# A change to a kernel

A Trainium2 kernel in raw Bass. Each change is traced through the code before it is run; then its result is given, and at the end why.

## The inputs

From the reference program:

~~~python
D_MODEL = 1024
BATCH = 1
SEQ = 512
DEPTH = 2
CHUNK = 64
N_MIXERS = 2
HEAD_DIM_GDN = 128
N_HEADS_GDN = D_MODEL // HEAD_DIM_GDN
GDN_DIM = N_HEADS_GDN * HEAD_DIM_GDN
CONV_K = 4
HEAD_DIM_FOX = 64
N_HEADS_FOX = D_MODEL // HEAD_DIM_FOX
FOX_DIM = N_HEADS_FOX * HEAD_DIM_FOX
Q_BLOCK = 128
N_GROUPS = 4
EXPERTS_PER_GROUP = 8
TOP_K = 2
D_EXPERT = D_MODEL // 4
EPS = 1e-6
kernel_name = 'hybrid_gdn_fox_hmoe_adaln'
_drawn_inputs = setup_inputs
def setup_inputs(seed: int = 0) -> dict:
    key = jax.random.key(seed)
    ks = jax.random.split(key, 24)
    nrm = lambda k, shape, s: jax.random.normal(k, shape, jnp.float32) * s
    n_a = (DEPTH + 1) // N_MIXERS
    n_b = DEPTH // N_MIXERS
    gdn_in = 4 * GDN_DIM + 2 * N_HEADS_GDN
    fox_in = 4 * FOX_DIM + N_HEADS_FOX
    dt = jnp.exp(jax.random.uniform(ks[7], (n_a, N_HEADS_GDN), jnp.float32,
                                    minval=math.log(1e-3), maxval=math.log(1e-1)))
    return {
        'x': nrm(ks[0], (BATCH, SEQ, D_MODEL), 1.0),
        'c': nrm(ks[1], (BATCH, D_MODEL), 1.0),
        'ada_w': nrm(ks[2], (DEPTH, D_MODEL, 6 * D_MODEL), 0.5 * D_MODEL ** -0.5),
        'ada_b': nrm(ks[3], (DEPTH, 6 * D_MODEL), 0.02),
        'gdn_w_in': nrm(ks[4], (n_a, D_MODEL, gdn_in), D_MODEL ** -0.5),
        'gdn_conv': nrm(ks[5], (n_a, CONV_K, 3 * GDN_DIM), CONV_K ** -0.5),
        'gdn_a_log': jnp.log(jax.random.uniform(ks[6], (n_a, N_HEADS_GDN), jnp.float32, minval=1.0, maxval=16.0)),
        'gdn_dt_bias': dt + jnp.log(-jnp.expm1(-dt)),
        'gdn_norm': 1.0 + nrm(ks[8], (n_a, HEAD_DIM_GDN), 0.02),
        'gdn_w_out': nrm(ks[9], (n_a, GDN_DIM, D_MODEL), GDN_DIM ** -0.5),
        'fox_w_in': nrm(ks[10], (n_b, D_MODEL, fox_in), D_MODEL ** -0.5),
        'fox_b_f': 3.0 + nrm(ks[11], (n_b, N_HEADS_FOX), 0.5),
        'fox_q_norm': 1.0 + nrm(ks[12], (n_b, HEAD_DIM_FOX), 0.02),
        'fox_k_norm': 1.0 + nrm(ks[13], (n_b, HEAD_DIM_FOX), 0.02),
        'fox_w_out': nrm(ks[14], (n_b, FOX_DIM, D_MODEL), FOX_DIM ** -0.5),
        'moe_w_group': nrm(ks[15], (DEPTH, D_MODEL, N_GROUPS), D_MODEL ** -0.5),
        'moe_b_group': nrm(ks[16], (DEPTH, N_GROUPS), 0.01),
        'moe_w_router': nrm(ks[17], (DEPTH, D_MODEL, N_GROUPS * EXPERTS_PER_GROUP), D_MODEL ** -0.5),
        'moe_b_router': nrm(ks[18], (DEPTH, N_GROUPS * EXPERTS_PER_GROUP), 0.01),
        'moe_w_gate_up': nrm(ks[19], (DEPTH, N_GROUPS, EXPERTS_PER_GROUP, D_MODEL, 2 * D_EXPERT), D_MODEL ** -0.5),
        'moe_w_down': nrm(ks[20], (DEPTH, N_GROUPS, EXPERTS_PER_GROUP, D_EXPERT, D_MODEL), D_EXPERT ** -0.5),
        'final_norm': 1.0 + nrm(ks[21], (D_MODEL,), 0.02),
    }
def setup_inputs(seed=0):
    import zlib
    import numpy as np
    out = dict(_drawn_inputs(seed))
    spreads = {}
    factors = {'gdn_norm': 6.449,
     'fox_b_f': 21.624,
     'fox_q_norm': 33.433,
     'fox_k_norm': 30.823,
     'moe_b_group': 30.096,
     'moe_b_router': 26.563,
     'final_norm': 7.515}
    for name, (base, spread) in spreads.items():
        noise = np.random.default_rng([zlib.crc32(name.encode()), seed]).standard_normal(out[name].shape)
        drawn = base * np.exp(spread * noise) if base else spread * noise
        out[name] = __import__('jax').numpy.asarray(drawn.astype(out[name].dtype))
    for name, factor in factors.items():
        out[name] = (out[name] * factor).astype(out[name].dtype)
    return out
~~~

## The kernel

This version passes the check below. Parts that the changes do not touch are left out, as marked.

~~~python
from contextlib import ExitStack
import numpy as np
import concourse.bass as bass
from concourse import mybir
F32 = mybir.dt.float32
F32R = mybir.dt.float32r
I32 = mybir.dt.int32
ALU = mybir.AluOpType
ACT = mybir.ActivationFunctionType
AX_X = mybir.AxisListType.X
P = 128
T, D = 512, 1024
NT, KD = T // P, D // P
H = 8
NG, EPG = 4, 8
NE = NG * EPG
DE = 256
CONV = 4
LEVELS = 7
EPS = 1e-6
ADA_W = 256
ADA_FIRST = 8
ADA_PER_HEAD = 5
ADA_LEVELS = (1, 4, 6)
PIECES = ((), (0, 1), (2,), (3,), (4, 5), (6,), (7,))
NEG = -1e30
WO = 3 * NT
MIX_W = 64 * H // 2 + 16
MORE = 7
NO_ROW = 8192
GDN, FOX = 0, 1
def ds(i, n):
    return bass.ds(i, n)
class Link:
    def __init__(self, eng, sem, passed=None):
        self.eng, self.sem, self.base, self.k, self.passed = eng, sem, 0, 0, passed
    def __call__(self, ins):
        self.k += 1
        ins.then_inc(self.sem, 1)
        self.eng.wait_ge(self.sem, self.base + self.k)
        if self.passed is not None and not isinstance(self.base, int):
            self.eng.sem_inc(self.passed, 1)
    def enter(self, i, per):
        self.start, self.per = self.base + self.k, per
        self.base, self.k = i * per + self.start, 0
    def leave(self, n):
        assert self.k == self.per, f"links per iteration: {self.k}"
        self.base, self.k = self.start + n * self.per, 0
def after(eng, sem, n):
    if not isinstance(n, int) or n > 0:
        eng.wait_ge(sem, n)
def build(nc, x, c, ada_w, ada_b, gdn_w_in, gdn_conv, gdn_a_log, gdn_dt_bias, gdn_norm, gdn_w_out,
# ... lines 53 to 55 left out
    with ctx:
        def sb(name, shape, dt=F32):
            return ctx.enter_context(nc.sbuf_tensor(name, shape, dt))
        def sb_over(tensor_at, name, shape):
            return nc.alloc_sbuf_tensor_at(name, shape, F32R, offset=tensor_at)
        def sb_next():
            return -(-nc.sbuf_base // 32) * 32
        def sem(name):
            return ctx.enter_context(nc.semaphore(name))
        def sems(name, n):
            return [sem(f"{name}{i}") for i in range(n)]
        ada_rows = nc.dram_tensor("ada_rows", (2, 6 * D), F32, kind="Internal").ap()
        h_rows = [nc.dram_tensor(f"h_rows{i}", (T, D), F32, kind="Internal").ap() for i in range(2)]
        x_rows = nc.dram_tensor("x_rows", (T, D), F32, kind="Internal").ap()
        y_rows = [nc.dram_tensor(f"y_rows{i}", (2 * T, D), F32, kind="Internal").ap() for i in range(2)]
        x_at = sb_next()
        X = sb("X", [P, NT, D])
# ... lines 73 to 75 left out
        Wr = sb("Wr", [P, 4, KD, 512])
# ... lines 77 to 87 left out
        before = sb("before", [P, P])
# ... lines 89 to 111 left out
        AR = 33 * 512
        arena = sb("arena", [P, AR])
        class Carve:
            def __init__(self, at=0):
                self.at = at
            def __call__(self, *shape, dt=None):
                n = int(np.prod(shape))
                v = arena[:, self.at:self.at + n]
                self.at += n
                assert self.at <= AR, self.at
                if dt is not None:
                    v = v.bitcast(dt)
                if len(shape) == 2:
                    v = v.rearrange("p (a b) -> p a b", a=shape[0])
                if len(shape) == 3:
                    v = v.rearrange("p (a b c) -> p a b c", a=shape[0], b=shape[1])
                return v
        cv = Carve()
        OT = cv(KD, T)
# ... lines 131 to 136 left out
        def first_item(a):
            flat = Wr[:, 1:4].rearrange("p s k n -> p (s k n)")
            v = flat[:, a * 2048:(a + 1) * 2048] if a < 6 else Dr[:, a - 6, :]
            return v.rearrange("p (k n) -> p k n", k=KD)
# ... lines 141 to 153 left out
        S = cv(P)
# ... lines 155 to 160 left out
        vraw, eg, vS, sgate, on = cv(NT, P), cv(NT, P), cv(NT, P), cv(NT, P), cv(NT, P)
# ... lines 162 to 205 left out
        Y = [arena[:, a:a + NT * D].rearrange("p (n d) -> p n d", n=NT) for a in (0, 8 * D)]
        PS = [ctx.enter_context(nc.psum_tensor(f"PS{i}", [P, 512], F32)) for i in range(8)]
# ... lines 208 to 225 left out
        h_hi, h_lo = sem("h_hi"), sem("h_lo")
        w_hi, w_lo, w_lo_pool = sem("w_hi"), sem("w_lo"), sem("w_lo_pool")
        x_out, x_back = sem("x_out"), sem("x_back")
        proj_ps = sem("proj_ps")
# ... lines 230 to 253 left out
        STAGES = ("idx", "xt_ps", "xt", "gu_ps", "sg", "ac", "at_ps", "at", "dn_ps", "y")
        stage_n = lambda name, j: j * len(STAGES) + (STAGES.index(name) + 1)
        M = {n: sem(f"moe_{n}") for n in ("xt_ps", "xt_a", "xt_b", "gu_ps", "sg", "ac", "at_ps", "at", "dn_ps", "ya", "yb", "cp")}
# ... lines 257 to 259 left out
        MX = [{n: sem(f"more{i}_{n}") for n in ("w", "moved", "next", "stage")} for i in range(2)]
# ... lines 261 to 265 left out
        def _(sp):
            def load(dst, src, s):
                sp.dma_start(dst, src).then_inc(s, 16)
            def ada_load(a, layer, col, free_sem, free_n):
                slot = a % 2
                after(sp, free_sem, free_n)
                load(Dr[:, slot, :].rearrange("p (k n) -> p k n", k=KD), ada_v[layer, :, :, ds(col, ADA_W)], ada_in[slot])
                load(bias_row[0:1, slot, :], ada_b[layer:layer + 1, ds(col, ADA_W)], ada_in[slot])
            def section_loads(w, h, slot, s):
                for m in range(4):
                    load(Wr[:, slot, :, m * P:m * P + P],
                         w[0, :, m * D:(m + 1) * D].rearrange("(k p) n -> p k n", p=P)[:, :, ds(h * P, P)], s)
# ... lines 278 to 302 left out
            def expert_load(i, e, slot):
                load(Wr[:, slot], moe_w_gate_up[i].rearrange("g e (k p) n -> (g e) p k n", p=P)[ds(e, 1)]
                     .rearrange("a p k n -> p (a k) n"), moe_w[slot])
            def down_load(i, e, slot):
                load(Dr[:, slot, :].rearrange("p (k n) -> p k n", k=2),
                     moe_w_down[i].rearrange("g e (k p) n -> (g e) p k n", p=P)[ds(e, 1)]
                     .rearrange("a p k n -> p (a k) n"), moe_d[slot])
            def ada_of_head(d, par, between):
                for q in range(ADA_PER_HEAD):
                    if q == 2:
                        between()
                    a = par + q
                    layer, col = (0, (d * 2 + 8 + q) * ADA_W) if q < 2 else (1, (d * 3 + (q - 2)) * ADA_W)
                    n = d * ADA_PER_HEAD + q - 1
                    if isinstance(n, int) and n <= 0:
                        ada_load(a, layer, col, ada_ps, ADA_FIRST)
                    else:
                        ada_load(a, layer, col, ada_sum2, n)
            def head_load(h, slot):
                sp.wait_ge(proj_ps, (h - 1) * 4)
                section_loads(gdn_w_in, h, slot, mix_w[slot])
            def out_load(w, nh, slot, s):
                load(Wr[:, slot], w[0].rearrange("(k p) n -> p k n", p=P)[:, :, nh * 512:nh * 512 + 512], s)
            def after_projection(layer):
                sp.wait_ge((proj_ps, fpj_ps)[layer], 4 * H)
                out_load((gdn_w_out, fox_w_out)[layer], 1, 1, mix_w[1])
                if layer == 0:
                    load(X[:], x.rearrange("a (n p) d -> p (a n) d", p=P), x_back)
                else:
                    sp.wait_ge(x_out, 16 * NT)
                    load(X[:], x_rows.rearrange("(n p) d -> p n d", p=P), x_back)
                for e in range(2):
                    expert_load(layer, e, e + 2)
            def first_out_load():
                sp.wait_ge(proj_ps, 4 * 7)
                out_load(gdn_w_out, 0, 0, mix_w[0])
# ... lines 339 to 345 left out
            def sublayer_rows(layer):
                for s in range(2):
                    if layer == 0:
                        sp.wait_ge(ada_out[s], 8 * ADA_PER_HEAD * H)
                if layer == 1:
                    sp.wait_ge(wo_ok, WO)
                load(gateB[:], ada_rows[layer, 2 * D:3 * D].partition_broadcast(P), gate_in)
                sp.wait_ge(n_h, 4 * 2 * layer + 4)
                load(shiftB[:], ada_rows[layer, 3 * D:4 * D].partition_broadcast(P), bc_in)
                load(scaleB[:], ada_rows[layer, 4 * D:5 * D].partition_broadcast(P), bc_in)
            def experts(i):
                m = M
                B = i * NE
# ... lines 359 to 383 left out
                def item_load(dst, w, e):
                    load(dst, w[i].rearrange("g e (k p) n -> (g e) p k n", p=P)[ds(e, 1)]
                         .rearrange("a p k n -> p (a k) n"), xm["w"])
# ... lines 387 to 390 left out
                    item_load(Wr[:, 2], moe_w_gate_up, e)
                with sp.Else():
                    sp.nop()
                sp.wait_ge(m["dn_ps"], B + NE - 2)
                down_load(i, NE - 1, 1)
                sp.wait_ge(m["dn_ps"], B + NE - 1)
                with sp.If(n_x > 0):
                    e = sp.value_load(item_i[0:1, 0:1], min_val=0, max_val=NE - 1)
                    item_load(down_slot, moe_w_down, e)
                with sp.Else():
                    sp.nop()
                with sp.If(n_x > 1):
                    with sp.Fori(1, n_x) as j:
                        e = sp.value_load(item_i[0:1, ds(j, 1)], min_val=0, max_val=NE - 1)
                        sp.wait_ge(xm["next"], j + 1)
                        item_load(Wr[:, 2], moe_w_gate_up, e)
                        item_load(down_slot, moe_w_down, e)
                with sp.Else():
                    sp.nop()
                sp.nop()
            def combine_load(i):
                sp.wait_ge(M["done"], i + 1)
                for n in range(NT):
                    for k in range(2):
                        load(Y[k][:, n, :], y_rows[i][k * T + n * P:k * T + n * P + P, :], y_in[n])
            sublayer_rows(0)
            experts(0)
            def pair_load(p, slot, n):
                after(sp, fpj_ps, n * 4)
                section_loads(fox_w_in, p, slot, mix_w[slot])
            sp.wait_ge(n_h, 8)
            load(shiftB[:], ada_rows[1, 0:D].partition_broadcast(P), bc_in)
            load(scaleB[:], ada_rows[1, D:2 * D].partition_broadcast(P), bc_in)
            pair_load(0, 0, 0)
            combine_load(0)
            pair_load(1, 1, 0)
            for n in range(NT):
                sp.wait_ge(wo_ok, 2 * NT + n + 1)
                load(x_rows[n * P:n * P + P, :], X[:, n, :], x_out)
            with sp.Fori(0, 3) as j:
                for u in range(2):
                    pair_load(j * 2 + (2 + u), u, j * 2 + (1 + u))
            sp.wait_ge(fpj_ps, 4 * 7)
            out_load(fox_w_out, 0, 0, mix_w[0])
            after_projection(1)
            sublayer_rows(1)
            experts(1)
            sp.wait_ge(n_h, 16)
            load(shiftB[:], final_norm.partition_broadcast(P), bc_in)
            combine_load(1)
            for n in range(NT):
                sp.wait_ge(fin_ok, n + 1)
                load(out[0, n * P:n * P + P, :], X[:, n, :], fin_out)
            sp.wait_ge(fin_out, 16 * NT)
        @block.tensor
        def _(pe):
            mm = nc.tensor.matmul
            tr = nc.tensor.transpose
            def tile(ap, n):
                return ap[:, n * P:n * P + P]
            def norm_transposes(phase, n):
                pe.wait_ge(n_h, 4 * phase + n + 1)
                if n >= 2:
                    hT_ready(phase, n - 2)
                for k in range(KD):
                    last = tr(PS[2 + 2 * (n % 2) + k // 4][:, (k % 4) * P:(k % 4) * P + P],
                              hrow[n % 2][:, k * P:k * P + P], ident[:])
                last.then_inc(n_tr, 1)
            def hT_ready(phase, n):
                pe.wait_ge(n_ta, 4 * phase + n + 1)
                pe.wait_ge(n_tb, 4 * phase + n + 1)
            def narrow(phase, tiles, w, width):
                for n in tiles:
                    hT_ready(phase, n)
                    for k in range(KD):
                        last = mm(PS[6][:, n * width:(n + 1) * width], tile(hT[:, k, :], n), w[:, k, :],
                                  start=(k == 0), stop=(k == KD - 1))
                return last
            pe.wait_ge(consts, 3)
            pe.wait_ge(small_in, 16 * 11)
            tr(PS[0][:, 0:P], rows_in[:], ident[:]).then_inc(cols_ps, 1)
            pe.wait_ge(act_setup, 1)
            for a in range(ADA_FIRST):
                if a % 2 == 0:
                    pe.wait_ge(ada_first[a // 2], 32)
                if a >= 2:
                    pe.wait_ge(ada_rowok, a - 1)
                for k in range(KD):
                    mm(PS[2 + a % 2][:, 0:ADA_W], cact[:, k:k + 1].to_broadcast([P, P]), first_item(a)[:, k, :],
                       start=(k == 0), stop=False)
                mm(PS[2 + a % 2][:, 0:ADA_W], ones[0:1, :], bias_first[:, a * ADA_W:(a + 1) * ADA_W],
                   start=False, stop=True).then_inc(ada_ps, 1)
            for n in range(NT):
                norm_transposes(0, n)
                if n == 1:
                    pe.wait_ge(small2_in, 16 * 10)
                if n > 0:
                    narrow(0, [n - 1], abW, 2 * H)
            narrow(0, [NT - 1], abW, 2 * H).then_inc(decay_ps, 1)
            def mm3(out_ap, a_hi, a_lo, b_hi, b_lo, k):
                mm(out_ap, a_hi, b_hi, start=(k == 0), stop=False)
                mm(out_ap, a_hi, b_lo, start=False, stop=False)
                return mm(out_ap, a_lo, b_hi, start=False, stop=(k == KD - 1))
            def project(s, slot, a, b):
                for f in range(a, b):
                    m, k = f // KD, f % KD
                    if f == 0:
                        if isinstance(s, int) and s < 2:
                            pe.wait_ge(w_lo_pool, KD * (s + 1))
                        else:
                            pe.wait_ge(w_lo, (s - 1) * KD)
                    if m == 0 and isinstance(s, int) and s == 0:
                        pe.wait_ge(h_lo, k + 1)
                    if k == 0:
                        n = s * 4 + (m - 1)
                        after(pe, ev_pj, n)
                    last = mm3(PS[m % 2][:], Whi[:, slot * KD + k, m * P:m * P + P], Wlo[:, slot * KD + k, m * P:m * P + P],
                               hHi[:, k, :], hLo[:, k, :], k)
                    if k == KD - 1:
                        last.then_inc(proj_ps, 1)
            project(0, 0, 0, KD)
            pe.wait_ge(decay_dve, 2)
            mm(PS[5][:, 0:32], upto[:], la, start=True, stop=True)
            mm(PS[5][:, 32:64], ones[:], la, start=True, stop=True).then_inc(decay_ps, 1)
            def ada_item(d, q, par):
                pe.wait_ge(ada_sum2, d * 5 + (q + 1))
                if q == 0:
                    pe.wait_ge(kd_ok, d + 1)
                else:
                    pe.wait_ge(ada_rowok, d * 5 + (ADA_FIRST + q))
                mm(PS[2][0:1, 0:ADA_W], ones[:, 0:1], ada_acc[:, (par + q) % 2, :], start=True, stop=True).then_inc(ada_ps, 1)
            def delta(d, fill, par):
                pe.wait_ge(row_ok, d + 1)
                after(pe, ada_rowok, d * 5 + ADA_FIRST)
                after(pe, ro_ok, d)
                for n in range(NT):
                    mm(tile(PS[2], n), lah[:, 0, n:n + 1].to_broadcast([P, P]), upto[:], start=True, stop=True)
                for n in range(NT):
                    last = mm(tile(PS[3], n), lah[:, 1, n:n + 1].to_broadcast([P, P]), ident[:], start=True, stop=True)
                last.then_inc(gb_ps, 1)
                fill(0, 5)
                pe.wait_ge(sq_ok, d + 1)
                mm(PS[4][:], ones[:], sqk, start=True, stop=True).then_inc(ss_ps, 1)
                mm(PS[5][:], ones[:], sqq, start=True, stop=True).then_inc(ss_ps, 1)
                after(pe, s_ok, d * 3)
                for n in range(NT):
                    last = tr(tile(PS[6], n), tile(qkv[2], n), ident[:])
                last.then_inc(v_ps, 1)
                fill(5, 8)
                pe.wait_ge(hat_ok, d + 1)
                pe.wait_ge(egb_ok, d + 1)
                for n in range(NT):
                    last = tr(tile(PS[2], n), tile(khat, n), ident[:])
                last.then_inc(k_ps, 1)
                fill(8, 9)
                pe.wait_ge(kb_ok, d + 1)
                for n in range(NT):
                    last = mm(tile(PS[3], n), tile(khat, n), tile(kb, n), start=True, stop=True)
                last.then_inc(kk_ps, 1)
                for n in range(NT):
                    last = mm(tile(PS[4], n), tile(khat, n), tile(qhat, n), start=True, stop=True)
                last.then_inc(qk_ps, 1)
                fill(9, 11)
                pe.wait_ge(xt_ok, d + 1)
                for n in range(NT):
                    last = tr(tile(PS[5], n), tile(XiT, n), ident[:])
                last.then_inc(x1_ps, 1)
                fill(11, 13)
                for l in range(1, LEVELS):
                    lv = d * (2 * LEVELS - 3) + 2 * l
                    if l == 1:
                        pe.wait_ge(x1_ok, d + 1)
                        pe.wait_ge(qkt_ok, d + 1)
                    else:
                        pe.wait_ge(lv_ok, lv - 3)
                    pe.wait_ge(nt_ok, d * 6 + l)
                    for n in range(NT):
                        last = mm(tile(PS[4], n), tile(nt[l], n), tile(Xi, n), start=True, stop=True)
                    last.then_inc(p_ps, 1)
                    fill(12 + l, 13 + l)
                    if l in ADA_LEVELS:
                        ada_item(d, ADA_LEVELS.index(l), par)
                    if l > 1:
                        pe.wait_ge(lv_ok, lv - 2)
                    pe.wait_ge(p_ok, d * 6 + l)
                    if l < LEVELS - 1:
                        for n in range(NT):
                            last = mm(tile(PS[5], n), tile(XiT, n), tile(Pp, n), start=True, stop=True)
                        last.then_inc(lv_ps, 1)
                    for n in range(NT):
                        last = mm(tile(PS[6], n), tile(Pp, n), tile(XiT, n), start=True, stop=True)
                    last.then_inc(lv_ps, 1)
                fill(19, 20)
                pe.wait_ge(lv_ok, (d + 1) * (2 * LEVELS - 3))
                for n in range(NT):
                    last = mm(tile(PS[4], n), tile(kwn, n), tile(XiT, n), start=True, stop=True)
                last.then_inc(wt_ps, 1)
                for n in range(NT):
                    last = mm(PS[5][:, 0:P], tile(XiT, n), tile(vb, n), start=True, stop=(n == 0))
                    if n > 0:
                        if n == 1:
                            pe.wait_ge(wt_ok, d + 1)
                        pe.wait_ge(s_ok, d * 3 + n)
                        last = mm(PS[5][:, 0:P], tile(nWT, n), S, start=False, stop=True)
                    last.then_inc(vn_ps, 1)
                    if n == 2:
                        ada_item(d, 3, par)
                    fill(20 + 2 * n, 21 + 2 * n)
                    if n == 0:
                        after(pe, ot_ok, d)
                        pe.wait_ge(qg_ok, d + 1)
                    else:
                        mm(tile(PS[7], n), S, tile(qg, n), start=True, stop=False)
                    pe.wait_ge(vn_ok, d * 4 + (n + 1))
                    last = mm(tile(PS[7], n), vnew[:, n % 2, :], tile(qkT, n), start=(n == 0), stop=True)
                    if n < NT - 1:
                        last = mm(PS[6][:, 0:P], tile(kdec_k, n), vnew[:, n % 2, :], start=True, stop=True)
                        last.then_inc(s_ps, 1)
                    else:
                        last.then_inc(o_ps, 1)
                    fill(21 + 2 * n, 22 + 2 * n)
# ... lines 612 to 616 left out
            def out_part(layer, w_sem, ready, fills):
                def fill(a, b):
                    for f in range(2 * (KD - 1) * a // fills, 2 * (KD - 1) * b // fills):
                        u, k = f // (KD - 1), f % (KD - 1)
                        if f == 0:
                            pe.wait_ge(ready, H - 1)
                            pe.wait_ge(w_sem[0], (layer + 1) * MIX_W)
                            out_banks_free(layer)
                        mm(PS[u][:], tile(OT[:, k, :], u), Wr[:, 0, k, :], start=(k == 0), stop=False)
                return fill
            def out_banks_free(layer):
                pe.wait_ge(ev_pj if layer == 0 else fev, 4 * H)
            project(0, 0, KD, 4 * KD)
            def step(s, slot):
                delta(s - 1, lambda a, b: project(s, slot, a, b), 1 - slot)
# ... lines 632 to 655 left out
            def experts(i):
                m = M
                B = i * NE
# ... lines 659 to 664 left out
                def slot_products(b):
                    pe.wait_ge(r_pos, NT * i + b + 1)
                    place = place1 if b % 2 == 0 else place2
                    for u in range(2 * NT):
                        last = mm(PS[5][:, 256 + b * NE:256 + (b + 1) * NE], place[:, u, :], ohd[u // NT][:, u % NT, :],
                                  start=(u == 0), stop=(u == 2 * NT - 1))
                    last.then_inc(slots_ps, 1)
                slot_products(0)
                def turn(u, n_in):
                    pe.wait_ge(m["xg"][u], n_in + 4 * B)
                    for k in range(KD):
                        last = tr(PS[2 + k // 4][:, (k % 4) * P:(k % 4) * P + P], xg[u][:, k * P:k * P + P], ident[:])
                    last.then_inc(m["xt_ps"], 1)
                def gate_up(e, u, slot, w_n):
                    pe.wait_ge(m["xt_a"], e + (B + 1))
                    pe.wait_ge(m["xt_b"], e + (B + 1))
                    pe.wait_ge(moe_w[slot], w_n * 16 + 4 * B)
                    for k in range(KD):
                        last = mm(PS[u][:], xgT[u][:, k, :], Wr[:, slot, k, :], start=(k == 0), stop=(k == KD - 1))
                    last.then_inc(m["gu_ps"], 1)
                def turn_act(e, u):
                    pe.wait_ge(m["ac"], e + (B + 1))
                    for k in range(2):
                        last = tr(tile(PS[4], k), ac[u][:, k * P:k * P + P], ident[:])
                    last.then_inc(m["at_ps"], 1)
                def down(e, u, w_n):
                    pe.wait_ge(m["at"], e + (B + 1))
                    pe.wait_ge(moe_d[u], w_n * 16 + 8 * B)
                    if not isinstance(e, int) or e > 0:
                        pe.wait_ge(m["ya"], e + B)
                        pe.wait_ge(m["yb"], e + B)
                    for nh in range(2):
                        for k in range(2):
                            last = mm(PS[6 + nh][:], acT[u][:, k, :],
                                      Dr[:, u, k * D + nh * 512:k * D + nh * 512 + 512], start=(k == 0), stop=(k == 1))
                    last.then_inc(m["dn_ps"], 1)
# ... lines 701 to 704 left out
                def step(e, q, w_n, d_n, x_n, rows=True):
                    gate_up(e, q % 2, (q + 2) % 4, w_n)
                    turn_act(e - 1, (q + 1) % 2)
                    if rows:
                        turn((q + 1) % 4, x_n)
                    down(e - 1, (q + 1) % 2, d_n)
# ... lines 711 to 808 left out
                def scores(u):
                    a, qt = u // NT, u % NT
                    w = (qt + 1) * P
                    after(pe, sc_ok, p * 8 + (u - 1))
                    mm(PS[2 + u % 2][:, 0:w], tile(qh, qt)[64 * a:64 * a + 64, :], kh[64 * a:64 * a + 64, 0:w],
                       start=True, stop=True).then_inc(sc_ps, 1)
# ... lines 815 to 841 left out
            def pair_step(s, slot):
                attend(s - 1, lambda a, b: project_pair(s, slot, a, b))
# ... lines 844 to 851 left out
        def _(act):
            A = nc.scalar.activation
            link = Link(act, act_link)
            eps_ap, one_ap = eps_c[:, 0:1], eps_c[:, 1:2]
            def cp(dst, src):
                return nc.scalar.copy(dst, src)
            def log_exp_tables():
                nc.scalar.preload_act_table_set("natural_log_exp_and_others")
            def rsqrt(dst, src, scale, bias, tmp=None):
                tmp = dst if tmp is None else tmp
                link(A(tmp, src, ACT.Ln, bias=eps_ap[0:dst.shape[0]], scale=scale))
                return A(dst, tmp, ACT.Exp, bias=bias, scale=-0.5)
            def scaled_rows(phase, n):
                i = phase // 2 - 1
                act.wait_ge(y_in[n], 32 * (i + 1))
                nc.scalar.mul(Y[0][:, n, :], Y[0][:, n, :], w1[:, n:n + 1]).then_inc(y1_ok, 1)
            def weights_hi(slot, pieces):
                for k in pieces:
                    cp(Whi[:, slot * KD + k, :], Wr[:, slot, k, :]).then_inc(w_hi, 1)
            def h_parts(phase):
                act.wait_ge(n_h, 4 * phase + NT)
                if phase:
                    act.wait_ge(x_out, 16 * NT)
                act.wait_ge(n_tb, 4 * phase + NT)
                act.wait_ge(n_ta, 4 * phase + NT)
                for k in range(KD):
                    cp(hHi[:, k, :], hT[:, k, :]).then_inc(h_hi, 1)
            def rstd_tile(phase, n):
                link(A(sq_junk, X[:, n, :], ACT.Square, accum_out=ss[:, n:n + 1]))
                rsqrt(rstd[:, n:n + 1], ss[:, n:n + 1], 1.0 / D, 0.0, ss[:, n:n + 1]).then_inc(n_rs, 1)
# ... lines 882 to 894 left out
            def take_tile(phase, n):
                act.wait_ge(n_tr, 4 * phase + n + 1)
                cp(hT[:, 0:4, n * P:n * P + P], PS[2 + 2 * (n % 2)][:].rearrange("p (k j) -> p k j", k=4)).then_inc(n_ta, 1)
# ... lines 898 to 927 left out
            def take_product(s, m):
                act.wait_ge(proj_ps, s * 4 + (m + 1))
                if m == 2:
                    act.wait_ge(conv_ok, s * 3 + 1)
                else:
                    after(act, conv_ok, s * 3 + (-1 if m == 1 else 0))
                cp(cin[m % 2][:, CONV - 1:], PS[m % 2][:]).then_inc(ev_pj, 1)
            def squares(s):
                A(sqk, qkv[1], ACT.Square)
                A(sqq, qkv[0], ACT.Square).then_inc(sq_ok, 1)
# ... lines 938 to 974 left out
            def ada_item(d, q, par):
                slot = (par + q) % 2
                act.wait_ge(ada_ps, d * 5 + (ADA_FIRST + q + 1))
                after(act, ada_out[slot], ada_stored(d, q, par))
                cp(ada_row[:, slot, :], PS[2][0:1, 0:ADA_W]).then_inc(ada_rowok, 1)
                act.wait_ge(ada_rowok, d * 5 + (ADA_FIRST + q + 1))
                layer, col = (0, (d * 2 + 8 + q) * ADA_W) if q < 2 else (1, (d * 3 + (q - 2)) * ADA_W)
                act.dma_start(ada_rows[layer:layer + 1, ds(col, ADA_W)], ada_row[:, slot, :]).then_inc(ada_out[slot], 16)
            def ada_stored(d, q, par):
                if isinstance(d, int):
                    return 16 * ((5 * d + q) // 2)
                return (d * 5 + (q - (par + q) % 2)) * 8
            def step(s, slot, w_n=None):
                delta(s - 1, lambda m: take_product(s, m), (slot + 1) % 2, w_n)
                end_of_step(s)
            def end_of_step(s):
                act.wait_ge(proj_ps, s * 4 + 4)
                after(act, ot_ok, s)
                A(gate_s, PS[1][:], ACT.Silu).then_inc(ev_pj, 1)
                act.wait_ge(conv_ok, s * 3 + 3)
                for m in range(3):
                    ins = A(qkv[m], qkv[m], ACT.Silu)
                link(ins)
                squares(s)
# ... lines 999 to 1013 left out
            def experts(i):
                m = M
                B = i * NE
# ... lines 1017 to 1020 left out
                def rows(e, u):
                    act.wait_ge(m["xt_ps"], e + (B + 1))
                    if not isinstance(e, int) or e >= 2:
                        act.wait_ge(m["gu_ps"], e + (B - 1))
                    cp(xgT[u][:, 0:4, :], PS[2][:].rearrange("p (k j) -> p k j", k=4)).then_inc(m["xt_a"], 1)
                def silu(e, u):
                    act.wait_ge(m["gu_ps"], e + (B + 1))
                    if not isinstance(e, int) or e >= 2:
                        act.wait_ge(m["ac"], e + (B - 1))
                    A(sg[u], PS[u][:, 0:DE], ACT.Silu).then_inc(m["sg"], 1)
                def act_turned(e, u):
                    act.wait_ge(m["at_ps"], e + (B + 1))
                    if not isinstance(e, int) or e >= 2:
                        act.wait_ge(m["dn_ps"], e + (B - 1))
                    cp(acT[u], PS[4][:, 0:2 * P].rearrange("p (k j) -> p k j", k=2)).then_inc(m["at"], 1)
                def result(e, u, y_n):
                    act.wait_ge(m["dn_ps"], e + (B + 1))
                    if y_n is not None:
                        act.wait_ge(m["y"][u], y_n + 8 * B)
                    cp(yo[u][:, 0:512], PS[6][:]).then_inc(m["ya"], 1)
                rows(0, 0)
                rows(1, 1)
                def step(e, q, y_n, more=True):
                    silu(e, q % 2)
                    if not isinstance(e, int) or e >= 1:
                        act_turned(e - 1, (q + 1) % 2)
                        if more:
                            rows(e + 1, (q + 1) % 2)
                        result(e - 1, (q + 1) % 2, y_n)
                def y_free(e):
                    n = (e - 1) // 2
                    return 16 * n if n > 0 else None
# ... lines 1053 to 1141 left out
            def pair_step(s, slot, w_n=None):
                attend(s - 1, lambda m: take_pair(s, m), 1 - slot, w_n)
# ... lines 1144 to 1155 left out
        def _(dve):
            TT, TS, STT = nc.vector.tensor_tensor, nc.vector.tensor_scalar, nc.vector.scalar_tensor_tensor
            link = Link(dve, dve_link)
            cpv = nc.vector.tensor_copy
            dve.wait_ge(cols_ps, 1)
            cpv(cols[:], PS[0][:, 0:P]).then_inc(cols_ok, 1)
            dve.wait_ge(consts, 4)
            xi = hT[:, 0, 0:P].bitcast(I32)
            xj = hT[:, 0, P:2 * P].bitcast(I32)
            xl = hT[:, 1, 0:P].bitcast(I32)
            xf = hT[:, 2, 0:P]
            link(TT(xi, xi, xj, ALU.bitwise_xor))
            for l in range(LEVELS):
                link(TS(xl, xi, l, None, ALU.logical_shift_right))
                link(TS(xf, xl, 1.0, -1.0, ALU.is_equal, ALU.mult))
                link(TT(negmask[:, l, :], xf, before[:], ALU.mult))
            dve.wait_ge(cols_ok, 1)
            def scale_one(phase):
                dve.wait_ge(bc_in, 32 * phase)
                link(TS(scaleB[:], scaleB[:], 1.0, None, ALU.add))
            def h_tile(phase, n):
                dve.wait_ge(n_rs, 4 * phase + n + 1)
                if n >= 2:
                    dve.wait_ge(n_tr, 4 * phase + n - 1)
                    if phase % 2:
                        dve.wait_ge(hr_out[n % 2], 16 * (2 * (phase // 2) + n // 2))
                link(STT(out=hrow[n % 2], in0=X[:, n, :], scalar=rstd[:, n:n + 1], in1=scaleB[:], op0=ALU.mult, op1=ALU.mult))
                TT(hrow[n % 2], hrow[n % 2], shiftB[:], ALU.add).then_inc(n_h, 1)
            def take_tile(phase, n):
                dve.wait_ge(n_tr, 4 * phase + n + 1)
                cpv(hT[:, 4:8, n * P:n * P + P], PS[3 + 2 * (n % 2)][:].rearrange("p (k j) -> p k j", k=4)).then_inc(n_tb, 1)
            dve.wait_ge(ada_rowok, ADA_FIRST)
            for n in range(NT):
                h_tile(0, n)
                if n > 0:
                    take_tile(0, n - 1)
            take_tile(0, NT - 1)
            def h_parts(phase):
                for k in range(KD):
                    dve.wait_ge(h_hi, phase // 2 * KD + k + 1)
                    TT(hLo[:, k, :], hT[:, k, :], hHi[:, k, :], ALU.subtract).then_inc(h_lo, 1)
            hn = lambda ap: ap.rearrange("p (h n) -> p n h", h=H)
            dve.wait_ge(decay_ps, 1)
            ab = PS[6][:, 0:NT * 2 * H].rearrange("p (n c) -> p n c", n=NT)
            link(TT(hn(t_ab), ab[:, :, 0:H], dtb[:].unsqueeze(1).to_broadcast([P, NT, H]), ALU.add))
            link(TS(t_ab2, t_ab, -1.0, None, ALU.mult))
            TT(t_ab2, t_ab2, t_ab, ALU.min)
            cpv(hn(beta), ab[:, :, H:2 * H]).then_inc(decay_dve, 1)
            h_parts(0)
            dve.wait_ge(decay_act, 1)
            link(STT(out=la, in0=t_ab, scalar=0.0, in1=t_ab2, op0=ALU.max, op1=ALU.add))
            dve.wait_ge(act_setup, 2)
            link(TT(hn(la), hn(la), nega[:].unsqueeze(1).to_broadcast([P, NT, H]), ALU.mult))
            link(TS(beta, beta, 1.0, None, ALU.add))
            nc.vector.reciprocal(beta, beta).then_inc(decay_dve, 1)
            dve.wait_ge(decay_ps, 2)
            link(cpv(gc, PS[5][:, 0:32]))
            link(cpv(egl, PS[5][:, 32:64]))
            TT(kdecay, egl, gc, ALU.subtract).then_inc(decay_dve, 1)
            dve.wait_ge(decay_act, 2)
            STT(out=nbeg, in0=nbeg, scalar=-1.0, in1=beta, op0=ALU.mult, op1=ALU.mult).then_inc(decay_dve, 1)
            dve.wait_ge(decay_dve, 4)
            def hcol(ap, d):
                return over(ap[:, ds(d * NT, NT)])
            def conv(s, m, taps_now=range(CONV)):
                src = cin[m % 2]
                for j in taps_now:
                    tap = taps[:, j * 3 + m:j * 3 + m + 1]
                    if j == 0:
                        dve.wait_ge(row_ok, s + 1)
                        dve.wait_ge(ev_pj, s * 4 + (m + 1))
                        link(TS(qkv[m], src[:, 0:T], tap, None, ALU.mult))
                    else:
                        ins = STT(out=qkv[m], in0=src[:, j:j + T], scalar=tap, in1=qkv[m], op0=ALU.mult, op1=ALU.add)
                        if j < CONV - 1:
                            link(ins)
                        else:
                            ins.then_inc(conv_ok, 1)
            def delta(d, s, split=True):
                after(dve, ot_ok, d)
                dve.wait_ge(gb_ps, d + 1)
                TT(t4(dT), t4(PS[2][:]), hcol(gc, d), ALU.subtract).then_inc(diff_ok, 1)
                dve.wait_ge(rr_ok, d * 2 + 1)
                TT(khat, qkv[1], sqk, ALU.mult)
                dve.wait_ge(rr_ok, d * 2 + 2)
                TT(qhat, qkv[0], sqq, ALU.mult).then_inc(hat_ok, 1)
                dve.wait_ge(hat_ok, d + 1)
                TT(kb, khat, PS[3][:], ALU.mult).then_inc(kb_ok, 1)
                dve.wait_ge(egb_ok, d + 1)
                TT(qg, qhat, egB, ALU.mult).then_inc(qg_ok, 1)
                dve.wait_ge(v_ps, d + 1)
                TT(t4(vb), t4(PS[6][:]), hcol(beta, d), ALU.mult).then_inc(vb_ok, 1)
                dve.wait_ge(k_ps, d + 1)
                TT(t4(kwn), t4(PS[2][:]), hcol(nbeg, d), ALU.mult)
                TT(t4(kdec_k), t4(PS[2][:]), hcol(kdecay, d), ALU.mult).then_inc(kd_ok, 1)
                dve.wait_ge(kk_ps, d + 1)
                dve.wait_ge(dT_ok, d + 1)
                TT(aT, PS[3][:], dT, ALU.mult).then_inc(at_ok, 1)
                dve.wait_ge(at_ok, d + 1)
                link(TT(t4(nt[0]), t4(aT), negmask[:, 0:1, :].to_broadcast([P, NT, P]), ALU.mult))
                TT(t4(XiT), t4(nt[0]), ident[:].unsqueeze(1).to_broadcast([P, NT, P]), ALU.add).then_inc(xt_ok, 1)
                dve.wait_ge(qk_ps, d + 1)
                TT(qkT, PS[4][:], dT, ALU.mult).then_inc(qkt_ok, 1)
                for l in range(1, LEVELS):
                    lv = d * (2 * LEVELS - 3) + 2 * l
                    if l < LEVELS - 1:
                        dve.wait_ge(lv_ps, lv - 1)
                        TT(Xi, Xi, PS[5][:], ALU.add).then_inc(lv_ok, 1)
                    dve.wait_ge(lv_ps, lv if l < LEVELS - 1 else lv - 1)
                    TT(XiT, XiT, PS[6][:], ALU.add).then_inc(lv_ok, 1)
                    for k in PIECES[l] if split else ():
                        dve.wait_ge(w_hi, d * KD + (2 * KD + k + 1))
                        at = ds((d % 2) * KD + k, 1)
                        TT(Wlo[:, at, :], Wr[:, 0:2].rearrange("p s k n -> p (s k) n")[:, at, :], Whi[:, at, :],
                           ALU.subtract).then_inc(w_lo, 1)
                    if s is not None and l in (2, 3):
                        conv(s, 0, (2 * l - 4, 2 * l - 3))
                    if s is not None and l in (5, 6):
                        conv(s, 1, (2 * l - 10, 2 * l - 9))
                for n in range(NT - 1):
                    dve.wait_ge(s_ps, d * 3 + (n + 1))
                    if n == 0:
                        cpv(S, PS[6][:, 0:P]).then_inc(s_ok, 1)
                    else:
                        dve.wait_ge(s_ok, d * 3 + n)
                        STT(out=S, in0=S, scalar=egl[:, ds(d * NT + n, 1)], in1=PS[6][:, 0:P],
                            op0=ALU.mult, op1=ALU.add).then_inc(s_ok, 1)
                if s is not None:
                    conv(s, 2)
                dve.wait_ge(ro_ok, d + 1)
                link(STT(out=t1, in0=PS[7][:], scalar=cols[:, 104:105], in1=rB, op0=ALU.mult, op1=ALU.mult))
                TT(OT[:, ds(d, 1), :].rearrange("p a t -> p (a t)"), t1, gate_s, ALU.mult).then_inc(ot_ok, 1)
            for m in range(3):
                conv(0, m)
            delta(0, 1)
            with dve.Fori(1, H - 2) as d:
                link.enter(d - 1, 2 + 3 * (CONV - 1))
                delta(d, d + 1)
                link.leave(H - 3)
            delta(H - 2, H - 1, split=False)
            delta(H - 1, None, split=False)
            def out_projection(layer):
                phase = 2 * layer + 1
                dve.wait_ge(x_back, 16 * (layer + 1))
                dve.wait_ge(gate_in, 16 * (2 * layer + 1))
                scale_one(phase)
                for u in range(2 * NT):
                    nh, n = u // NT, u % NT
                    cs = slice(nh * 512, nh * 512 + 512)
                    dve.wait_ge(wo_ps, layer * 2 * NT + u + 1)
                    if u > 0:
                        dve.wait_ge(wo_ok, layer * WO + u)
                    link(TT(ymul, PS[u % 2][:], gateB[:, cs], ALU.mult))
                    TT(X[:, n, cs], X[:, n, cs], ymul, ALU.add).then_inc(wo_ok, 1)
                    if u > NT:
                        h_tile(phase, u - NT - 1)
                    if u == 2 * NT - 1:
                        take_tile(phase, 0)
                take_tile(phase, 1)
                h_tile(phase, NT - 1)
                for n in range(2, NT):
                    take_tile(phase, n)
            def route(i):
                red = nc.vector.tensor_reduce
                b4 = lambda ap, w: ap.unsqueeze(2).to_broadcast([P, NT, w])
                iot = lambda w: iota_e[:, 0:w].unsqueeze(1).to_broadcast([P, NT, w])
                dve.wait_ge(r_ps, i + 1)
                link(TT(lg, PS[6][:, 0:NT * (NG + NE)].rearrange("p (n c) -> p n c", n=NT),
                        routB[:, i, :].unsqueeze(1).to_broadcast([P, NT, NG + NE]), ALU.add))
                grp, exp_l = lg[:, :, 0:NG], lg[:, :, NG:]
                def first_max(src, w, mval, onehot, scratch):
                    link(red(mval, src, AX_X, ALU.max))
                    link(TT(scratch, src, b4(mval, w), ALU.is_equal))
                    link(STT(out=scratch, in0=scratch, scalar=-1000.0, in1=iot(w), op0=ALU.mult, op1=ALU.add))
                    link(red(mi, scratch, AX_X, ALU.min))
                    link(TT(onehot, scratch, b4(mi, w), ALU.is_equal))
                first_max(grp, NG, gm, geq, gidx)
                link(TT(gidx, grp, b4(gm, NG), ALU.subtract))
                g_of = geq.unsqueeze(3).to_broadcast([P, NT, NG, EPG])
                e4 = lambda ap: ap.rearrange("p n (g e) -> p n g e", g=NG)
                link(TT(e4(el), e4(exp_l), g_of, ALU.mult))
                link(TS(e4(tmp32), g_of, -NEG, NEG, ALU.mult, ALU.add))
                link(TT(el, el, tmp32, ALU.add))
                first_max(el, NE, m1, oh1, tmp32)
                link(STT(out=el, in0=oh1, scalar=4 * NEG, in1=el, op0=ALU.mult, op1=ALU.add))
                first_max(el, NE, m2, oh2, tmp32)
                TS(both[:, NT * NE:], oh1[:, 0, :], 0.0, None, ALU.mult)
                TT(both[:, 0:NT * NE].rearrange("p (n e) -> p n e", n=NT), oh1, oh2, ALU.add).then_inc(r_both, 1)
                TT(e21, m2, m1, ALU.subtract).then_inc(r_both, 1)
                dve.wait_ge(r_e, i + 1)
                link(red(gz, gidx, AX_X, ALU.add))
                link(nc.vector.reciprocal(gp, gz))
                link(TS(w1, e21, 1.0, None, ALU.add))
                link(nc.vector.reciprocal(w1, w1))
                link(TT(w1, w1, gp, ALU.mult))
                link(TT(w2, w1, e21, ALU.mult))
                for k, oh in enumerate((oh1, oh2)):
                    link(TT(ohd[k], oh, b4(dest1[:, k, :], NE), ALU.mult))
                dve.wait_ge(r_rank, i + 1)
                for k, oh in enumerate((oh1, oh2)):
                    link(TT(tmp32, PS[5][:, 0:NT * NE].rearrange("p (n e) -> p n e", n=NT), oh, ALU.mult))
                    link(red(posf[:, k, :], tmp32, AX_X, ALU.add))
                place_slots(i, 0)
                slot_table(i, 0, 1)
            def place_slots(i, b):
                if b > 0:
                    dve.wait_ge(r_pos, NT * i + b)
                    link(TS(posb, posf, -float(b * P), None, ALU.add))
                if b >= 2:
                    dve.wait_ge(slots_ps, NT * i + b - 1)
                place = place1 if b % 2 == 0 else place2
                for u in range(2 * NT):
                    ins = TS(place[:, u, :], iota_r[:], (posb if b else posf)[:, u // NT, u % NT:u % NT + 1], None, ALU.is_equal)
                ins.then_inc(r_pos, 1)
            def further_items(i):
                red = nc.vector.tensor_reduce
                slot_table(i, 1, NT)
                cnt = PS[5][:, NT * NE:(NT + 1) * NE]
                link(TS(over_n, cnt, P + 0.5, None, ALU.is_gt))
                for b in range(2, NT):
                    link(STT(out=over_n, in0=cnt, scalar=b * P + 0.5, in1=over_n, op0=ALU.is_gt, op1=ALU.add))
                row, col = iota_e[:].unsqueeze(2).to_broadcast([P, NE, NE]), iota_e[:].unsqueeze(1).to_broadcast([P, NE, NE])
# ... lines 1378 to 1393 left out
            def slot_table(i, b0, b1):
                cs = slice(b0 * NE, b1 * NE)
                dve.wait_ge(slots_ps, NT * i + b1)
                link(TS(slot_t[:, cs], PS[5][:, 256 + b0 * NE:256 + b1 * NE], 0.5, float(NO_ROW), ALU.is_lt, ALU.mult))
                link(STT(out=slot_f[:, cs], in0=PS[5][:, 256 + b0 * NE:256 + b1 * NE], scalar=-1.0, in1=slot_t[:, cs], op0=ALU.add, op1=ALU.add))
                cpv(slot_i[:, cs], slot_f[:, cs])
                link(TS(slot_t[:, cs], slot_f[:, cs], T - 0.5, float(-T), ALU.is_ge, ALU.mult))
                ins = TT(slot_g[:, cs], slot_f[:, cs], slot_t[:, cs], ALU.add)
                if b0 == 0:
                    ins.then_inc(idx_ok, 1)
                else:
                    link(ins)
            def experts(i):
                m = M
                B = i * NE
                def rows(e, u):
                    dve.wait_ge(m["xt_ps"], e + (B + 1))
                    if not isinstance(e, int) or e >= 2:
                        dve.wait_ge(m["gu_ps"], e + (B - 1))
                    cpv(xgT[u][:, 4:8, :], PS[3][:].rearrange("p (k j) -> p k j", k=4)).then_inc(m["xt_b"], 1)
                def product(e, u):
                    dve.wait_ge(m["sg"], e + (B + 1))
                    if not isinstance(e, int) or e >= 2:
                        dve.wait_ge(m["at_ps"], e + (B - 1))
                    TT(ac[u], sg[u], PS[u][:, DE:2 * DE], ALU.mult).then_inc(m["ac"], 1)
                def result(e, u, y_n):
                    dve.wait_ge(m["dn_ps"], e + (B + 1))
                    if y_n is not None:
                        dve.wait_ge(m["y"][u], y_n + 8 * B)
                    cpv(yo[u][:, 512:D], PS[7][:]).then_inc(m["yb"], 1)
                def step(e, q, y_n, more=True):
                    product(e, q % 2)
                    if not isinstance(e, int) or e >= 1:
                        if more:
                            rows(e + 1, (q + 1) % 2)
                        result(e - 1, (q + 1) % 2, y_n)
# ... lines 1430 to 1477 left out
            def finish_tile(phase, n):
                if phase < 4:
                    h_tile(phase, n)
                    if n > 0:
                        take_tile(phase, n - 1)
                else:
                    dve.wait_ge(n_rs, 4 * phase + n + 1)
                    STT(out=X[:, n, :], in0=X[:, n, :], scalar=rstd[:, n:n + 1], in1=shiftB[:], op0=ALU.mult, op1=ALU.mult).then_inc(fin_ok, 1)
# ... lines 1486 to 1540 left out
        def _(pool):
            g = nc.gpsimd
            link = Link(pool, pool_link, pool_passed)
            def passed():
                pool.sem_inc(pool_passed, 1)
# ... lines 1546 to 1569 left out
            def weights_lo(slot, n, pieces=range(KD)):
                for k in pieces:
                    pool.wait_ge(w_hi, n + (k + 1))
                    at = ds(slot * KD + k, 1)
                    if not isinstance(slot, int):
                        passed()
                    g.tensor_tensor(Wlo[:, at, :], Wr[:, 0:2].rearrange("p s k n -> p (s k) n")[:, at, :], Whi[:, at, :],
                                    ALU.subtract).then_inc(w_lo_pool, 1)
# ... lines 1578 to 1581 left out
            def head_rows(s):
                after(pool, conv_ok, s * 3)
                if not isinstance(s, int):
                    passed()
                g.tensor_copy(taps[:].unsqueeze(2), cols[:, 0:3 * CONV * KD].rearrange("p (c h) -> p c h", h=KD)[:, :, ds(s, 1)])
                g.tensor_copy(lah[:, 0, :], la[:, ds(s * NT, NT)])
                g.tensor_copy(lah[:, 1, :], beta[:, ds(s * NT, NT)]).then_inc(row_ok, 1)
# ... lines 1589 to 1633 left out
            def experts(i):
                m = M
                B = i * NE
# ... lines 1637 to 1645 left out
                def gather(e, u):
                    g.indirect_dma_start(out=xg[u], out_offset=None, in_=rows_of,
                                         in_offset=bass.IndirectOffsetOnAxis(ap=gidx_i[:, u, :], axis=0),
                                         bounds_check=T - 1, oob_is_err=False).then_inc(m["xg"][u], 16)
                def pick(e, u):
                    g.tensor_copy(gidx_i[:, u, :], slot_g[:, ds(e, 1)]).then_inc(m["cp"], 1)
                def scatter(e, u):
                    g.indirect_dma_start(out=y_rows[i], out_offset=bass.IndirectOffsetOnAxis(ap=sidx[:, u, :], axis=0),
                                         in_=yo[u], in_offset=None, bounds_check=2 * T - 1,
                                         oob_is_err=False).then_inc(m["y"][u], 16)
# ... lines 1656 to 1740 left out
_INS = ['x', 'c', 'ada_w', 'ada_b', 'gdn_w_in', 'gdn_conv', 'gdn_a_log', 'gdn_dt_bias', 'gdn_norm', 'gdn_w_out',
        'fox_w_in', 'fox_b_f', 'fox_q_norm', 'fox_k_norm', 'fox_w_out', 'moe_w_group', 'moe_b_group',
        'moe_w_router', 'moe_b_router', 'moe_w_gate_up', 'moe_w_down', 'final_norm']
def kernel(**inputs):
# ... lines 1745 to 1750 left out
    for name in _INS:
        a = _np.ascontiguousarray(inputs[name])
        arrays[f"in_{name}_dram"] = a
        args.append(nc.dram_tensor(f"in_{name}_dram", a.shape, _mybir.dt.from_np(a.dtype), kind="ExternalInput").ap())
    args.append(nc.dram_tensor("out_0_dram", (1, T, D), F32, kind="ExternalOutput").ap())
# ... lines 1756 to 1759 left out
~~~

## The check

Each version is built for the chip and then run in the instruction-level simulator with its race detector on. The run must end, and the outputs must be finite and agree with the reference within bounds. A version can fail by a data race, a semaphore race, a deadlock, NaN or inf, wrong values, a read of memory that it has not written, or a refusal by the build. The simulator fills memory that was never written with NaN and refuses most reads of bytes that still belong to an earlier tile.

## Change 1, to the kernel above

~~~diff
--- before.py
+++ after.py
@@ -1264,7 +1264,7 @@
                     dve.wait_ge(lv_ps, lv if l < LEVELS - 1 else lv - 1)
                     TT(XiT, XiT, PS[6][:], ALU.add).then_inc(lv_ok, 1)
                     for k in PIECES[l] if split else ():
-                        dve.wait_ge(w_hi, d * KD + (2 * KD + k + 1))
+                        pass
                         at = ds((d % 2) * KD + k, 1)
                         TT(Wlo[:, at, :], Wr[:, 0:2].rearrange("p s k n -> p (s k) n")[:, at, :], Whi[:, at, :],
                            ALU.subtract).then_inc(w_lo, 1)
~~~

### Trace

1. The diff has one hunk, in the vector engine's `delta(d, s, split)`. `dve.wait_ge(w_hi, d * KD + (2 * KD + k + 1))` becomes `pass`. The touched code is the loop `for k in PIECES[l] if split else ():`, whose instruction reads `Wr[:, 0:2]` and `Whi[:, at, :]`, writes `Wlo[:, at, :]` and increments `w_lo`. The index is `at = ds((d % 2) * KD + k, 1)`. Semaphore `w_hi` loses one waiter; no shape changes.

2. Who writes `Whi`? The scalar engine does: `cp(Whi[:, slot * KD + k, :], Wr[:, slot, k, :]).then_inc(w_hi, 1)` in `weights_hi`. The vector engine reads those bytes in the subtraction. This is a cross-engine read after write, and `w_hi` is the semaphore raised by the writer.

3. Values of the removed wait: with KD = 8, d = 0 and k = 0 it is 17, which means heads 0 and 1 (16 pieces) are done and piece 0 of head 2 as well. For d = 0, k = 7 it is 24. For d = 3, k = 0 it is 41; for d = 5, the last with split true, k = 7, it is 64. So delta(d) splits head d + 2 into slot d % 2, and the total of 64 matches 8 heads times 8 pieces.

4. Can another wait on the vector queue imply the same fact? Before the subtraction at level l stand `dve.wait_ge(lv_ps, ...)` and `TT(XiT, XiT, PS[6][:], ALU.add)`. `lv_ps` is raised by the tensor engine after `pe.wait_ge(p_ok, d * 6 + l)`. The increment of `p_ok` is in the left-out scalar `delta`, or another left-out place, so where `weights_hi` stands relative to it is not visible.

5. Suppose the scalar engine raises `p_ok` by the copy of PS[4] to `Pp`. If `weights_hi(slot, PIECES[l])` is issued before that copy in level l, `p_ok` could cover it, since the Trainium skill's PSUM page describes the ScalarE queue as strict FIFO. If it is issued after, nothing covers it. PIECES[1] = (0, 1) at l = 1, PIECES[6] = (7,) at l = 6. Both sides use the same `PIECES` by level, which fits a scalar copy placed after the critical Pp copy to fill time while the tensor engine goes on. The lines that decide this are left out.

6. Does FIFO issue even suffice if the copy comes first? By the strict FIFO of step 5 it likely would: a later increment by the same engine, here `p_ok`, comes after its earlier copy. The kernel's own waits do not speak against this: `act.wait_ge(ada_rowok, ...)` follows the scalar engine's own copy, and `link` waits between dependent instructions on one engine. So that chain stands or falls with the place of `weights_hi`, which is left out.

7. Could the loads close it for `Wr`? `Wr[:, slot]` is written by `section_loads(gdn_w_in, h, slot, mix_w[slot])` on the sync queue after `sp.wait_ge(proj_ps, (h - 1) * 4)`. For head 2 that is `proj_ps` 4. The vector engine has no printed wait on `mix_w` in this loop; the scalar engine has to wait for it before reading `Wr` (a left-out line, with `w_n` passed). The removed wait therefore ordered the vector read of `Wr` after the DMA too, by way of the scalar copy.

8. What about stale data? Slot 0 of `Whi` before head 2 holds head 0, whose pieces are finite. A subtraction that ran early would use old `Whi` or old `Wr`, giving a finite but wrong `Wlo`; `project` reads `Wlo` after `w_lo`. The detector should object before the output comparison, as the accesses are unordered.

9. Does the removal harm counts? `w_lo` is still raised once per piece: 6 deltas times 8, and `pe.wait_ge(w_lo, (s - 1) * KD)` still is met: 8 for s = 2, 48 for s = 7. No deadlock arises. `w_hi` is also waited on by the pool's `weights_lo`, which is unchanged. Relaxing a wait on `w_hi` cannot make an increment ambiguous, unless the loop's order leaned on it.

10. Does reuse of `Wlo` stay safe against head d's projection? The write follows `lv_ps` of delta(d), by which time head d's projection, issued before delta(d) on the tensor queue, has raised `proj_ps`; that order is unaffected by the removal.

11. Weighing: the removed line is the only printed order between the scalar write of `Whi[:, at, :]` and the vector read of it, and the only printed link to the DMA into `Wr`. A cover through `p_ok` rests on left-out lines and on same-queue completion. The forecast is a data race on `Whi` at d = 0, l = 1, k = 0 or 1, with wrong values behind it if it went unflagged.

Verdict before the run: it fails with a data race (chance of passing: 7 in 100).

### Result

The version failed with a data race.

~~~text
RaceCondition: Single-core race (core 0)
READ(Wr) without proper synchronization with prior op WRITE(Wr) that updates mix_w0 to 80, but this READ only waited on mix_w0 >= 64. The prior op is SDMA packets on HWDGE queue of SP (qSPDynamicHW) engines 0,1,2,3,4,5,6,7,8,9,10,11,12,13,14,15 (#42 on engine 0).
Prior Instruction I-103 :  SP DMACopy wait:S[proj_ps]>=4 out=[dt.float32@Wr_set:[[16384, 128], [512, 8], [1, 128]]] in=[dt.float32@in_gdn_w_in_dram_set+256:[[4112, 128], [526336, 8], [1, 128]]] queue=qSPDynamicHW mode=Copy oob_is_err=True cce_op=AluOpType.bypass single_packet=False ant_dge_precooked=True  update:S[mix_w0]+=16
Current Instruction I-7229 : DVE TensorTensor out=[dt.float32r@Wlo_51_set:[[8192, 128], [1, 512]]] in=[dt.float32@Wr_set:[[16384, 128], [1, 512]], dt.float32r@Whi_52_set:[[8192, 128], [1, 512]]] op=AluOpType.subtract  update:S[w_lo]++1
~~~

## Why change 1 failed

Another version passed the same check. Against the failing version:

~~~diff
--- before.py
+++ after.py
@@ -498,7 +498,7 @@
                         if isinstance(s, int) and s < 2:
                             pe.wait_ge(w_lo_pool, KD * (s + 1))
                         else:
-                            pe.wait_ge(w_lo, (s - 1) * KD)
+                            pass
                     if m == 0 and isinstance(s, int) and s == 0:
                         pe.wait_ge(h_lo, k + 1)
                     if k == 0:
@@ -1264,7 +1264,7 @@
                     dve.wait_ge(lv_ps, lv if l < LEVELS - 1 else lv - 1)
                     TT(XiT, XiT, PS[6][:], ALU.add).then_inc(lv_ok, 1)
                     for k in PIECES[l] if split else ():
-                        pass
+                        dve.wait_ge(w_hi, d * KD + (2 * KD + k + 1))
                         at = ds((d % 2) * KD + k, 1)
                         TT(Wlo[:, at, :], Wr[:, 0:2].rearrange("p s k n -> p (s k) n")[:, at, :], Whi[:, at, :],
                            ALU.subtract).then_inc(w_lo, 1)
~~~

The read of `Wr` in the `Wlo` subtraction lost its only printed order after the load. `section_loads` sends four DMAs per head, each adding 16 to the slot's semaphore, `mix_w0` for heads 0 and 2. Head 0 brings it to 64, and head 2, gated by `sp.wait_ge(proj_ps, (h - 1) * 4)` = 4, runs from 80 to 128. I-103 is the first of these: it waits for `proj_ps>=4` and its source offset 256 is 2 × 128.

I-7229 has offset 0 in `Wr`, which fits d = 0, l = 1, k = 0. It reads all 512 columns, so it needs all four loads, a count of 128. The detector credits it only with 64.

The restored `dve.wait_ge(w_hi, d * KD + (2 * KD + k + 1))`, 17 here, orders the read after the scalar `cp` of that piece. That copy likely waits for the load itself, on a left-out line. This cures the fault, since the copy and the load must both precede the subtraction. The other hunk only drops the tensor engine's wait on `w_lo`; it adds no order to `Wr`, so it cannot be the cure.

The rule comes from the message and from the Trainium skill's DMA page: data has landed only after the full increment. On a chip nothing printed holds the subtraction back until that load has landed, so a late load would give a wrong `Wlo`; not run.

The trace in hindsight. Step 7 decided it: the removed wait "ordered the vector read of `Wr` after the DMA too", and its `proj_ps` 4 matches I-103. Step 11 put the reported race on the wrong buffer, "a data race on `Whi` at d = 0, l = 1, k = 0 or 1"; the message names `Wr`, at offset 0, hence k = 0. Whether `Whi` would be flagged as well is not run, though likely. Step 5's "Both sides use the same `PIECES` by level" was a guess, as the scalar calls are left out. The result settles the doubt of steps 4 to 6: no other wait, `lv_ps` included, carried the head 2 load to this read. The counts 17, 24, 41, 64 and 48 hold on recounting.

To carry over. When a wait on a copying engine's semaphore is removed, check the copy's source as well as its destination: the same wait may be the reader's only order after the DMA that filled the source.
